# A change to a kernel

A Trainium2 kernel in raw Bass. Each change is traced through the code before it is run; then its result is given, and at the end why.

## The inputs

From the reference program:

~~~python
D_MODEL = 1024
BATCH = 1
SEQ = 1024
DEPTH = 1
DEC_BATCH = 8
DEC_SEQ = 8
PAST_LEN = 8192
PAGE_SIZE = 128
N_BRANCH = 4
W_BR = D_MODEL // 2
POOL_WINDOWS = (2, 4, 8, 16)
N_POOL_GROUPS = 4
POOL_GW = W_BR // N_POOL_GROUPS
POOL_PREV = max(POOL_WINDOWS) - 1
SCONV_K = 3
CCONV_K = 31
CHUNK = 128
N_SGU_GROUPS = 4
SGU_GW = W_BR // N_SGU_GROUPS
N_MEM = 256
N_XHEADS = 4
XHEAD_DIM = D_MODEL // N_XHEADS
D_FF = 4 * D_MODEL
EPS = 1e-6
SPLIT_POINTS = (W_BR, 2 * W_BR, 3 * W_BR, 4 * W_BR, 6 * W_BR, 8 * W_BR)
PROJ_W = 8 * W_BR + N_BRANCH * D_MODEL
kernel_name = 'gated_parallel_pool_conv_sgu_conformer_decoder_step'
~~~

The reference program's inputs, by name, type and shape:

~~~text
x_prompt: float32 [1, 1024, 1024]
x_sample: float32 [8, 8, 1024]
state_pool: float32 [1, 8, 15, 512]
state_sconv: float32 [1, 8, 2, 512]
state_cconv: float32 [1, 8, 30, 512]
cache_mem_k: float32 [1, 8, 256, 4, 256]
cache_mem_v: float32 [1, 8, 256, 4, 256]
mem_prompt: float32 [1, 256, 1024]
norm_mix_g: float32 [1, 1024]
w_in: float32 [1, 1024, 8192]
pool_w: float32 [1, 4, 128, 128]
pool_scale: float32 [1, 512]
sconv_w: float32 [1, 3, 512]
sgu_ln_g: float32 [1, 512]
sgu_ln_b: float32 [1, 512]
sgu_w: float32 [1, 4, 128, 128]
sgu_b: float32 [1, 4, 128]
cconv_w: float32 [1, 31, 512]
cconv_b: float32 [1, 512]
cconv_ln_g: float32 [1, 512]
cconv_ln_b: float32 [1, 512]
w_branch: float32 [1, 4, 512, 1024]
b_gate: float32 [1, 4, 1024]
w_mix_out: float32 [1, 1024, 1024]
norm_x_g: float32 [1, 1024]
norm_mem_g: float32 [1, 1024]
w_xq: float32 [1, 1024, 1024]
w_xk: float32 [1, 1024, 1024]
w_xv: float32 [1, 1024, 1024]
w_xo: float32 [1, 1024, 1024]
norm_ffn_g: float32 [1, 1024]
w_ff1: float32 [1, 1024, 4096]
w_ff2: float32 [1, 4096, 1024]
norm_f_g: float32 [1024]
~~~

## The kernel

This version passes the check below. Parts that the changes do not touch are left out, as marked.

~~~python
import itertools
from contextlib import ExitStack
import concourse.bass as bass
from concourse import mybir
F32 = mybir.dt.float32
F32R = mybir.dt.float32r
ALU = mybir.AluOpType
ACT = mybir.ActivationFunctionType
AX_X = mybir.AxisListType.X
P = 128
D_MODEL = 1024
SEQ = 1024
DEC_B, DEC_L = 8, 8
N_SAMPLE = DEC_B * DEC_L
T = SEQ + N_SAMPLE
W_BR = 512
KT = D_MODEL // P
CT = W_BR // P
N_MEM = 256
MT = N_MEM // P
HEADS = 4
HEAD_DIM = D_MODEL // HEADS
D_FF = 4 * D_MODEL
# ... lines 24 to 33 left out
REGION = KT * TILE
EXT_D = CCONV_H + SEQ + DEC_B * (CCONV_H + DEC_L)
EXT_A = POOL_H + SEQ + DEC_B * (POOL_H + DEC_L)
EXT_B = SCONV_H + SEQ + DEC_B * (SCONV_H + DEC_L)
# ... lines 38 to 77 left out
HALVES = [slice(0, HT), slice(HT, T)]
PAIRS = KT // 2
# ... lines 80 to 151 left out
def bank_pairs():
    last, table = {b: None for b in range(4)}, {}
    used = {b: b - 4 for b in range(4)}
    for n in range(7 * U1 + T2):
        at = divmod(n, 7) if n < 7 * U1 else n - 7 * U1
        count = 3 if n < 7 else 4 if n < 7 * U1 + T2 - PAIRS else 2
        b = min(range(count), key=lambda b: used[b])
# ... lines 159 to 175 left out
assert sum(TAPS_D.values()) + sum(sum(t) for t in TAPS_CU) + sum(TAPS_A + TAPS_B) == CT * CCONV_K
class Chain:
    def __init__(self, eng, sem):
        self.eng, self.sem, self.n = eng, sem, 0
    def link(self, ins):
        self.n += 1
        ins.then_inc(self.sem, 1)
        self.eng.wait_ge(self.sem, self.n)
# ... lines 184 to 187 left out
def _build(nc, a, o, scratch, ctx):
    base = nc.sbuf_base + (-nc.sbuf_base) % 32
    def at(name, shape, offset, dt=F32):
        return nc.alloc_sbuf_tensor_at(name, shape, dt, offset=base + offset)
    def S(name):
        return ctx.enter_context(nc.semaphore(name))
    Q = [REGION * i for i in range(5)]
    R1 = Q[2]
# ... lines 196 to 207 left out
    h_hi = at("h_hi", [P, KT, T], Q[0], F32R)
    h_lo = at("h_lo", [P, KT, T], Q[1], F32R)
    x_res = at("x_res", [P, KT, T], Q[0])
    xs_hi = at("xs_hi", [P, KT, T], Q[1], F32R)
    xs_lo = at("xs_lo", [P, KT, T], Q[2], F32R)
    area = {p: Q[1] + i * 4 * 2 * HT * 4 for p, i in {1: 0, 6: 1, 5: 2, 2: 4, 7: 5, 3: 6, 4: 7}.items()}
    opnd = {p: at(f"opnd{p}", [P, PAIRS, 2, HT], area[p], F32R) for p in ORDER}
    o_s = Q[1] + 3 * 4 * 2 * HT * 4
# ... lines 216 to 225 left out
    stage = [at(f"stage{i}", [P, 7, HT], Q[0] + i * (REGION - 7 * HT * 4)) for i in range(2)]
    s1, u2 = tmp[2][:, HALVES[0]], tmp[2][:, HALVES[1]]
    u3, u4 = tmp[1][:, HALVES[0]], tmp[1][:, HALVES[1]]
    merged = at("merged", [P, KT, T], Q[4])
    br_hi = [at(f"br_hi{i}", [P, CT, T], Q[3 - i], F32R) for i in range(2)]
    br_lo = [at(f"br_lo{i}", [P, CT, T], Q[3 - i] + CT * TILE, F32R) for i in range(2)]
    mv_hi = at("mv_hi", [P, KT, T], Q[3], F32R)
    mv_lo = at("mv_lo", [P, KT, T], Q[4], F32R)
# ... lines 234 to 240 left out
    oA = R1 + 27200
    xring = at("xring", [P, 4, 1024], oA)
    ext_a = at("ext_a", [P, 2, EXT_A], oA)
    sums = at("sums", [P, 2, EXT_A], oA + 9792)
    pooled = at("pooled", [P, T], oA + 19584)
    mem_hi = at("mem_hi", [P, KT, N_MEM], oA + 16384, F32R)
    mem_lo = at("mem_lo", [P, KT, N_MEM], oA + 24576, F32R)
    kv_out = at("kv_out", [P, MT, W_BR], oA + 12288)
    tail_d = at("tail_d", [N_SAMPLE, 2, W_BR], oA + 8192)
    tail_a = at("tail_a", [N_SAMPLE, 2, W_BR], oA + 23936)
    tail_b = at("tail_b", [N_SAMPLE, 2, W_BR], o_t)
    v_out = at("v_out", [N_SAMPLE, W_BR], oA)
    oV = R1 + 59968
    v_tok = at("v_tok", [P, 9, W_BR], oV)
    b_h = at("b_h", [P, T], Q[4])
    ext_b = at("ext_b", [P, EXT_B], Q[4] + TILE)
    oR = R1 + 78464
    vring = at("vring", [P, 2, T], oR)
    oring = at("oring", [P, 2, T], oR + 2 * TILE)
    prod = at("prod", [P, DEC_B, DEC_L, CCONV_K], oR + 2 * TILE)
    oK = oR + 4 * TILE
    ws_t = at("ws_t", [P, HEADS, P], oK)
    bd_t = at("bd_t", [N_SAMPLE, HEADS, N_SAMPLE], oK + 2048)
    st_pool = at("st_pool", [P, CT, 120], oK + 3072)
    st_sc = at("st_sc", [P, CT, 16], oK + 4992)
    vec_a = at("vec_a", [P, VA_N * 4], oK + 5248)
    pool_wt = at("pool_wt", [P, CT, P], oK + 5888)
    small = at("small", [P, 128], oK + 7936)
    assert oK + 8448 <= 5 * REGION
    sc_raw = at("sc_raw", [16, W_BR], o_t)
    vec_raw = at("vec_raw", [VA_N + VB_N, W_BR], o_t + 2048)
    ln_g = at("ln_g", [P, W_BR], o_t)
    ln_b = at("ln_b", [P, W_BR], o_t + 2048)
    bias_s = at("bias_s", [P, HEADS, P], o_t + TILE)
    tailbuf = at("tailbuf", [P, CT, CCONV_H + N_SAMPLE], o_t + TILE + 2048)
    g_area = {5: Q[3], 6: Q[3] + 4 * 2 * HT * 4, 7: Q[2], 4: Q[2] + 4 * 2 * HT * 4}
    g_opnd = {p: at(f"g_opnd{p}", [P, PAIRS, 2, HT], g_area[p], F32R) for p in g_area}
    g_opnd_f = {p: at(f"g_opnd_f{p}", [P, PAIRS, 2, HT], g_area[p]) for p in g_area}
    g_slot_at = {1: oR + TILE, 6: oK, 2: Q[4], 3: Q[4] + TILE, 5: o_w + 4096, 7: o_w + 12288, 4: o_w + 20480}
    g_slot = {p: at(f"g_slot{p}", [P, 2, PAIRS, P], g_slot_at[p], F32R) for p in g_slot_at}
    g_slot_f = {p: at(f"g_slot_f{p}", [P, 2, PAIRS, P], g_slot_at[p]) for p in g_slot_at}
    g_raw = {b: at(f"g_raw_{b}", [P, PAIRS, P], o_w + ofs)
             for b, ofs in (("A11", 0), ("A12", 2048), ("A21", 8192), ("A22", 10240))}
    g_tmp = at("g_tmp", [P, 2, PAIRS, P], o_w + 16384)
    br_lo_f = [at(f"br_lo_f{i}", [P, CT, T], Q[3 - i] + CT * TILE) for i in range(2)]
    ss = small[:, 0:11]
    bn = small[:, 16:70].rearrange("p (t s) -> p t s", t=9)
    bn_mv = small[:, 72:90].rearrange("p (t s) -> p t s", t=9)
    v_rstd = small[:, 91:100]
    inv_cnt = small[:, 104:119]
    kvring = at("kvring", [P, 4, MT * D_MODEL], Q[1])
# ... lines 292 to 297 stand in the diff
    p_s = at("p_s", [P, D_MODEL // 2], Q[1] + 65536)
    pt_hi = [at(f"pt_hi{i}", [P, MT, 512], (o_t + TILE, Q[1])[i], F32R) for i in range(2)]
    pt_lo = [at(f"pt_lo{i}", [P, MT, 512], (o_t + 2 * TILE, Q[1] + 4096)[i], F32R) for i in range(2)]
    qm = [at(f"qm{i}", [P, KT * N_SAMPLE], o_t + TILE + (i // 2) * TILE + (i % 2) * 2048) for i in range(4)]
    probs = at("probs", [P, 4, N_MEM], o_t)
    sm = at("sm", [P, 60], o_t + 4096)
    y_t = [at("y_t0", [P, 4, D_MODEL], area[1]), at("y_t1", [P, 4, D_MODEL], area[5])]
    y_s = at("y_s", [P, D_MODEL], area[7])
    gf = at("gf", [P, D_MODEL], area[7] + 4096)
    junk = at("junk", [P, 2, D_MODEL], area[7] + 8192)
    fst = at("fst", [P, 3, 9], area[7] + 16384)
    def y_tile(t):
        return y_t[t // 4][:, t % 4, :] if t < 8 else y_s[:, :]
    PS = ctx.enter_context(nc.psum_tensor("PS", [P, 8, 512], F32))
    def pset(n):
        k = (n + (N_XO if n >= N_XO else 0)) % 2
        return PS[:, 3 * k:3 * k + 3, :]
    def accumulated(n, sems):
        return sems[n % 2], n // 2 + 1
    def product_of(u, p):
        b = 2 * BANKS[u, K_OF[p]][0]
        return PS[:, b:b + 2, 0:HC]
    def gate_product(u, p):
        b = 2 * GATE_BANKS[u, p][0]
        return PS[:, b:b + 2, 0:HC]
    def gate_rows(u, r):
        return ((oring[:, 0, :], oring[:, 1, :]), (tmp[0][:, :], vring[:, 0, :]))[u % 2][r]
    def gate_quarter(u, which):
        return gate_rows(u, int(which[0]) - 1)[:, HALVES[int(which[1]) - 1]]
    def gate_source(p):
        if p in (1, 2, 4):
            return g_raw[{1: "A11", 2: "A12", 4: "A22"}[p]][:, :, :]
        return {5: g_slot_f[5][:, 1, :, :], 6: g_slot_f[6][:, 1, :, :], 7: g_tmp[:, 0, :, :], 3: g_tmp[:, 1, :, :]}[p]
    def gate_operand(p, j):
        if p in g_opnd:
            return g_opnd[p][:, j, 0, :], g_opnd[p][:, j, 1, :]
        kt, cols = {1: (2 * j, HALVES[0]), 2: (2 * j + 1, HALVES[0]), 3: (2 * j + 1, HALVES[1])}[p]
        return h_hi[:, kt, cols], h_lo[:, kt, cols]
    def h_quarters(j):
        views = {}
        for e in range(2):
            for h in range(2):
                views["hi", e, h] = h_hi[:, 2 * j + e, HALVES[h]].bitcast(F32)
                views["lo", e, h] = h_lo[:, 2 * j + e, HALVES[h]].bitcast(F32)
        return views
    def gate_raw_in(block, u):
        return 16 * (u + 1) + {"A11": SETUP, "A21": VECTORS}.get(block, 0)
    def gate_stored(u):
        return g_out[u % 2], 32 * (u // 2 + 1)
    def product2_of(t):
        b = 2 * BANKS[t][0]
        return PS[:, b:b + 2, 0:HC]
    def two(ap):
        return ap.rearrange("p (c n) -> p c n", c=2)
    def sums_tmp(j):
        return s_tmp[:, j, :, :]
    def w_source(p):
        if p in (1, 2, 4):
            return raw1[{1: "A11", 2: "A12", 4: "A22"}[p]][:, :, :]
        return {5: slot_f[5][:, 1, :, :], 6: slot_f[6][:, 1, :, :], 7: sums_tmp(0), 3: sums_tmp(1)}[p]
    def w2_block(block, q, h):
        return raw2[block][q][:, PAIRS * h:PAIRS * h + PAIRS, :]
    def held(i, j):
        return opnd[HELD2[(2 * i + j // 4) % 5]][:, j % 4, :, :]
    def held_pair(i, r, part):
        return opnd[HELD2[(2 * i + r // 2) % 5]][:, 2 * (r % 2):2 * (r % 2) + 2, part, :]
    def quarter(q, which):
        return x_res[:, 2 * q + (which > 20), HALVES[which % 10 - 1]]
    def xs_tile(m):
        return x_res[:, m, :] if m < KT - 1 else tmp[1][:, :]
    def hidden(u, p):
        return stage[u % 2][:, p - 1, :]
# ... lines 370 to 380 stand in the diff
        return PS[:, 3, :].rearrange("p (a h m t) -> p a m h t", a=2, h=2, m=2)[:, pair, part, :, :]
    def flat(ap):
        return ap.rearrange("p a b -> p (a b)")
    def spans(ap):
        return [ap[:, 0:2 * CW].rearrange("p (c n) -> p c n", c=2), ap[:, 2 * CW:T]]
    def pspans(n):
        s = pset(n)
        return [s[:, 0:2, 0:CW], s[:, 2, 0:T - 2 * CW]]
    def pieces(ap):
        return [ap[:, 0:2 * CW].rearrange("p (c n) -> p c n", c=2), ap[:, 2 * CW:SEQ],
                ap[:, SEQ:T].rearrange("p (b l) -> p b l", b=DEC_B)]
    def ppieces(n):
        s = pset(n)
        return [s[:, 0:2, 0:CW], s[:, 2, 0:TAIL],
                s[:, 2, TAIL:TAIL + N_SAMPLE].rearrange("p (b l) -> p b l", b=DEC_B)]
    def epieces(ext, head):
        return [ext[:, head:head + 2 * CW].rearrange("p (c n) -> p c n", c=2), ext[:, head + 2 * CW:head + SEQ],
                eseq(ext, head, head)]
    def eseq(ext, head, first):
        s = ext[:, head + SEQ:head + SEQ + DEC_B * (head + DEC_L)].rearrange("p (b l) -> p b l", b=DEC_B)
        return s[:, :, first:first + DEC_L]
    def eseqs(ext, head, first, count):
        s = ext[:, head + SEQ:head + SEQ + DEC_B * (head + DEC_L)].rearrange("p (b l) -> p b l", b=DEC_B)
        return s[:, :, first:first + count]
    def eheads(ext, head):
        s = ext[:, head + SEQ:head + SEQ + DEC_B * (head + DEC_L)].rearrange("p (b l) -> p b l", b=DEC_B)
        return s[:, :, 0:head]
    def sample_sums(ct):
        return slots_d[:, ct + 1, CCONV_H + SEQ:CCONV_H + SEQ + N_SAMPLE]
    def va(row, ct):
        return vec_a[:, 4 * row + ct:4 * row + ct + 1]
    ready = [S("acc0_ready"), S("acc1_ready")]
    drained = [S("acc0_drained"), S("acc1_drained")]
    aux_ready, aux_drained = S("aux_ready"), S("aux_drained")
    w_in_dram = [S("w_raw0"), S("w_raw1")]
    w_hi_done, w_split, w_begun = S("w_hi_done"), S("w_split"), S("w_begun")
    sample_prod, sample_sum = S("sample_prod"), S("sample_sum")
    lane_hi, lane_split = S("lane_hi"), S("lane_split")
    def pooled_slabs(z):
        return z if z < Z_LANES else z - (S_GATE - Z_LANES)
    def split_done(z, half=1):
        if Z_LANES <= z < S_GATE:
            return lane_split, z - Z_LANES + 1
        return w_split, 2 * pooled_slabs(z) + half + 1
    act_step, dve_step, pool_step = S("act_step"), S("dve_step"), S("pool_step")
    ident_ready, ones_ready, zeros_ready = S("ident_ready"), S("ones_ready"), S("zeros_ready")
    x_in = [S(f"x_in{i}") for i in range(4)]
    setup_in, maps_in, vec_in, bd_in, ws_masked = (S("setup_in"), S("maps_in"), S("vec_in"), S("bd_in"),
                                                    S("ws_masked"))
    sq_done, var_done, std_done, xn_ready = S("sq_done"), S("var_done"), S("std_done"), S("xn_ready")
# ... lines 431 to 454 left out
    xres_in = [S(f"xres_in{i}") for i in range(4)]
# ... lines 456 to 459 left out
    bulk_in = [S(f"bulk_in{i}") for i in range(4)]
# ... lines 461 to 466 left out
    qm_ready, ks_t, ss_ready = S("qm_ready"), S("ks_t"), S("ss_ready")
    sm_mx, sm_e, sm_p, sm_t, sm_pt, so_ready, so_copied, so_t, so_hi, so_lo = (
        S("sm_mx"), S("sm_e"), S("sm_p"), S("sm_t"), S("sm_pt"), S("so_ready"), S("so_copied"), S("so_t"),
# ... lines 470 to 483 left out
    xt_dram, br_dram, kv_dram = scratch["xt"], scratch["branch"], scratch["kv"]
# ... lines 485 to 520 left out
    def _(sp):
        def slab(z, src, i=None, per=0, kts=KT):
# ... lines 523 to 528 left out
            sp.dma_start(dst, src).then_inc(w_in_dram[z % 2], 16)
# ... lines 530 to 537 left out
        def load(dst, src, sem=setup_in):
            sp.dma_start(dst, src, allow_slow_non_contiguous=True).then_inc(sem, 16)
# ... lines 540 to 548 left out
        load(x_gain[:, 0, :], a["norm_mix_g"].broadcast_to([P, D_MODEL]), gain_in[0])
# ... lines 550 to 555 left out
        for n in range(4, 11):
# ... lines 557 to 559 left out
            if n == 7:
                load(x_gain[:, 1, :], a["norm_mem_g"].broadcast_to([P, D_MODEL]), gain_in[1])
# ... lines 562 to 581 left out
        def gate_weights(block, u):
            if u == 0:
                sp.wait_ge(w_begun, S_GATE)
            elif block == "A11":
                sp.wait_ge(g_w_lo, gate_done(u - 1, 1))
                sp.wait_ge(g_sums, 4 * (u - 1) + SUM_OF[7])
            elif block == "A12":
                sp.wait_ge(g_w_lo, gate_done(u - 1, 2))
                sp.wait_ge(g_sums, 4 * (u - 1) + SUM_OF[3])
            elif block == "A21":
# ... lines 592 to 616 left out
        def branch_slab(x):
            z = S_GATE + x
            if x == 0:
                sp.wait_ge(g_w_lo, 7 * UG)
            elif x == 1:
                for p in (5, 7, 4):
                    sp.wait_ge(g_done, gate_done(UG - 1, p))
            if x < 2:
                dst = w_raw[:, z % 2, :].rearrange("p (k n) -> p k n", k=CT)
                sp.dma_start(dst, w_branch[BRANCHES[0]][:, :, 2 * P * x:2 * P * (x + 1)]).then_inc(w_in_dram[z % 2], 16)
            else:
                slab(z, w_branch[BRANCHES[x // 4]][:, :, 2 * P * (x % 4):2 * P * (x % 4 + 1)], kts=CT)
        def gate_load(x):
            q, m = x // 8, x % 8
            c = 8 * BRANCHES[q] + m
            if x < 2:
                sp.wait_ge(g_squashed, 4 * UG)
                sp.wait_ge(g_taken, 6 * UG)
            else:
                sp.wait_ge(gated, x - 1)
            sp.wait_ge(*gate_stored(c // 2))
            sp.dma_start(tmp[1 + x % 2][:, :], hid_dram[c // 2][:, T * (c % 2):T * (c % 2) + T]).then_inc(g_in[x % 2], 16)
        for u in range(UG):
            for block in ("A11", "A12", "A21", "A22"):
                gate_weights(block, u)
            if u >= 1:
                gate_store(u - 1)
        branch_slab(0)
        branch_load(0)
        branch_slab(1)
        branch_load(1)
        gate_store(UG - 1)
        gate_load(0)
        gate_load(1)
        for x in range(2, 16):
            branch_slab(x)
            gate_load(2 * x - 2)
            gate_load(2 * x - 1)
            if x in (6, 10):
                branch_load(x // 4 + 1)
        gate_load(30)
        gate_load(31)
        def square(z0, w, m0, m1):
            with sp.Fori(0, (m1 - m0) // 2) as i:
                for j in range(2):
                    col = sp.snap(i * 2 * P + (m0 + j) * P)
                    slab(z0 + m0 + j, w[:, :, bass.ds(col, P)], i, 2)
        square(S_MIX, w_sq["w_mix_out"], 0, 2)
        sp.wait_ge(g_done, 7 * UG)
        for i in range(4):
            sp.dma_start(x_res[:, 2 * i:2 * i + 2, :],
                         xt_dram[2 * i:2 * i + 2].rearrange("k p t -> p k t")).then_inc(xres_in[i], 16)
# ... lines 669 to 681 stand in the diff
                sp.wait_ge(moving_used, n + 1)
            else:
# ... lines 684 to 699 stand in the diff
                sp.wait_ge(*split_done(S_FF - 1))
            elif block == "A11":
                sp.wait_ge(w_op_lo, done(u - 1, 1))
                sp.wait_ge(w_sums, 4 * (u - 1) + SUM_OF[7])
            elif block == "A12":
                sp.wait_ge(w_op_lo, done(u - 1, 2))
                sp.wait_ge(w_sums, 4 * (u - 1) + SUM_OF[3])
            elif block == "A21":
                sp.wait_ge(w_sums, 4 * (u - 1) + SUM_OF[5])
            else:
                sp.wait_ge(w_sums, 4 * (u - 1) + SUM_OF[5])
                sp.wait_ge(w_op_lo, done(u - 1, 4))
            e, m = int(block in ("A12", "A22")), 2 * u + int(block in ("A21", "A22"))
            sp.dma_start(raw1[block][:, :, :], w_ff1[e][:, :, P * m:P * m + P]).then_inc(raw_in[block], 16)
        def block_load(block, c, q):
            if c == 1:
                k = {"A21": 3, "A22": 5, "A12": 6}.get(block)
                if k is None:
                    sp.wait_ge(w_sums, summed(6, q, 1))
                else:
                    sp.wait_ge(w_op_lo, half_done(x_of(k, q, 1)))
            elif block == "A11":
                sp.wait_ge(w_op_lo, 7 * (UG + U1))
                if q == 3:
                    sp.wait_ge(wino, done(U1 - 1, 3))
            elif block == "A12":
                if q == 0:
                    sp.wait_ge(wino, done(U1 - 1, 7))
                else:
                    sp.wait_ge(h_sq, 4 * U1)
                    sp.wait_ge(h_t, 4 * U1)
            else:
                sp.wait_ge(wino, done(U1 - 1, 3 if block == "A21" else 4))
            if c > 0 or q > 0:
                sp.wait_ge(raw_in[block], blocks_in(block, c, q) - 16)
            e, m = int(block in ("A12", "A22")), 2 * q + int(block in ("A21", "A22"))
            sp.dma_start(raw2[block][q][:, :, :], w_ff2[c, e][:, :, P * m:P * m + P]).then_inc(raw_in[block], 16)
        def unit_store(u):
            sp.wait_ge(h_sq, 4 * u + 4)
            sp.wait_ge(h_t, 4 * u + 4)
            sp.dma_start(hid_dram[u], flat(stage[u % 2][:, :, :])).then_inc(
                stage_out[u % 2], 16)
        def operand_load(i, r):
            c, k = divmod(i, 7)
            p = ORDER2[k]
            sp.wait_ge(wino, held_free(2 * i + r // 2))
            for u in range(2):
                sp.wait_ge(*unit_stored(8 * c + 2 * r + u))
            if i > 0:
                sp.wait_ge(*operand_in(i - 1, r))
# ... lines 750 to 753 left out
        def residual_load(i):
            sp.dma_start(x_res[:, i, :], x2_dram[i]).then_inc(xres_in[i // 2], 16)
# ... lines 756 to 788 left out
        for i in range(1, I2):
# ... lines 790 to 798 left out
            for q in range(4):
                if i == 1:
                    block_load("A22", 0, q)
                elif i == 3:
                    block_load("A21", 1, q)
                elif i == 5:
                    block_load("A11", 1, q)
                    block_load("A22", 1, q)
                elif i == 6:
                    block_load("A12", 1, q)
            if i == I2 - 2:
                sp.dma_start(gf[:, :], a["norm_f_g"].unsqueeze(0).broadcast_to([P, D_MODEL])).then_inc(gain_in[1], 16)
# ... lines 811 to 818 left out
    def _(pool):
# ... lines 820 to 826 left out
        for b in range(DEC_B):
# ... lines 828 to 830 left out
        def split(z, i=None):
# ... lines 832 to 834 left out
            for half in range(2):
# ... lines 836 to 838 left out
                count = 2 * pooled_slabs(z) + half + 1
                pool.wait_ge(w_hi_done, count if i is None else i * 4 + count)
# ... lines 841 to 843 left out
        pool.wait_ge(bd_in, 16 * DEC_B)
# ... lines 845 to 853 left out
        for ct in range(CT):
# ... lines 855 to 862 left out
            for l in range(DEC_L):
                ins = nc.gpsimd.tensor_tensor(prod[:, :, l, :],
                                              eseqs(slots_d[:, ct + 1, :], CCONV_H, l, CCONV_K),
                                              taps_w.unsqueeze(1).broadcast_to([P, DEC_B, CCONV_K]), ALU.mult)
# ... lines 867 to 893 left out
        pool.wait_ge(bulk_in[1], 16)
        pool.wait_ge(ready[(N_Q + 7) % 2], (N_Q + 7) // 2 + 1)
        nc.gpsimd.tensor_tensor(flat(v_hi[:, :, :]), kvring[:, 1, :], ones[:, 0:1].broadcast_to([P, MT * D_MODEL]),
                                ALU.mult).then_inc(at_vh, 1)
        pool.wait_ge(at_vh, 1)
        nc.gpsimd.tensor_tensor(flat(v_lo[:, :, :]), kvring[:, 1, :], flat(v_hi[:, :, :]).bitcast(F32),
# ... lines 900 to 966 left out
    def _(pe):
# ... lines 968 to 981 left out
        def wait_half(z, half, i=None, per_z=0):
            sem, count = split_done(z, half)
            pe.wait_ge(sem, count if i is None else i * (2 * per_z) + count)
# ... lines 985 to 1031 left out
        def square_sum(name, n, count):
            take_aux(name)
            pe.wait_ge(sumsq, count)
# ... lines 1035 to 1047 left out
        def kv_group(name, z, quarter):
# ... lines 1049 to 1051 left out
            for kk in range(2):
                wait_half(z, kk)
                kt = 2 * quarter + kk
                for e, (m, w) in enumerate(((mem_hi, w_hi), (mem_lo, w_hi), (mem_hi, w_lo))):
                    for mt in range(MT):
                        mm = mmul(PS[:, 6 + mt, :], m[:, kt, mt * P:(mt + 1) * P],
                                  w[:, z % 2, kk * W_BR:(kk + 1) * W_BR],
                                  start=(kt == 0 and e == 0), stop=(kt == KT - 1 and e == 2))
                        if kk == 0 and e == 0 and mt == 0:
# ... lines 1061 to 1083 left out
        def tails(name, head, count):
            take_aux(name)
            pe.wait_ge(tails_ready, count)
# ... lines 1087 to 1166 left out
        for z, (kind, j) in enumerate(PHASE1):
            if kind == "K":
                kv_group(f"K{j // 4}", z, j % 4)
            elif z > 0:
# ... lines 1171 to 1209 left out
        def gate_bank_free(u, p):
# ... lines 1211 to 1218 left out
            elif before[1] == 1:
# ... lines 1220 to 1239 left out
        for x in range(32):
# ... lines 1241 to 1243 left out
            elif x == 1:
# ... lines 1245 to 1261 left out
        pe.wait_ge(bulk_in[0], 16)
        for g in range(4):
            if g == 2:
                pe.wait_ge(*accumulated(N_Q + 6, drained))
            for kk in range(2):
                for mt in range(MT):
                    kt = 2 * g + kk
                    mm = tr(PS[:, K_BANKS[g], (2 * kk + mt) * P:(2 * kk + mt + 1) * P],
                            kvring[:, 0, mt * D_MODEL + kt * P:mt * D_MODEL + (kt + 1) * P], ident[:, :])
# ... lines 1271 to 1287 left out
        def attend(G, dt):
# ... lines 1289 to 1292 left out
            d0 = (G // 2) * HEAD_DIM + dt * P
            for mt in range(MT):
                for e, (v_, p_) in enumerate(((v_hi, pt_hi), (v_lo, pt_hi), (v_hi, pt_lo))):
                    mm = mmul(PS[:, 6 + dt, :], v_[:, mt, d0:d0 + P], p_[G % 2][:, mt, :],
                              start=(mt == 0 and e == 0), stop=(mt == 1 and e == 2))
            mm.then_inc(pv_ready, 1)
        def keys_turned(b):
            n = 2 + b
            pe.wait_ge(bulk_in[n % 4], 16 * (n // 4 + 1))
            for kt in range(KT):
                for mt in range(MT):
                    mm = tr(PS[:, kt // 2, (2 * (kt % 2) + mt) * P:(2 * (kt % 2) + mt + 1) * P],
                            kvring[:, n % 4, mt * D_MODEL + kt * P:mt * D_MODEL + (kt + 1) * P], ident[:, :])
            mm.then_inc(ks_t, 1)
        for u in range(32 + 4):
            if u + 3 < 32:
                score(u + 3)
            if u < 32:
                pe.wait_ge(p_ready, u + 1)
                if u == 0:
                    pe.wait_ge(at_kl, 4)
                if u >= 2:
                    pe.wait_ge(pt_lo_done, u - 1)
                for mt in range(MT):
                    mm = tr(PS[:, 4 + u % 2, mt * P:(mt + 1) * P], probs[:, u % 4, mt * P:(mt + 1) * P],
                            ident[:, :])
                mm.then_inc(pt_ready, 1)
            if u == 35:
                pe.wait_ge(e_ready, 32)
                keys_turned(0)
            if u in ATTEND:
                attend(*ATTEND[u])
        def sample_scores(b):
            pe.wait_ge(ks_a, b + 1)
            pe.wait_ge(ks_d, b + 1)
            pe.wait_ge(qm_ready, b + 1)
            for pair in range(2):
                for dt in range(2):
                    for h in (2 * pair, 2 * pair + 1):
                        d = 2 * h + dt
                        mm = mmul(PS[sample_half(h), 4 + pair, 0:N_MEM], qm[b % 4][:, d * N_SAMPLE:(d + 1) * N_SAMPLE],
                                  kt_s[:, b % 2, d, :], start=(b == 0 and dt == 0), stop=(b == 7 and dt == 1))
            mm.then_inc(ss_ready, 1)
        for b in range(1, DEC_B):
            pe.wait_ge(ks_a, b)
            pe.wait_ge(ks_d, b)
            keys_turned(b)
            if b == 1:
                pe.wait_ge(o_lo, 16)
                pe.wait_ge(pt_lo_done, 32)
            if b >= 1:
                sample_scores(b - 1)
        sample_scores(DEC_B - 1)
        product_chunk(N_XO, S_XO, 0, mv_hi, mv_lo)
        product_chunk(N_XO, S_XO, 1, mv_hi, mv_lo, kts=range(0, 3))
        pe.wait_ge(sm_p, 1)
        for pair in range(2):
            for mt in range(MT):
                mm = tr(sample_turned(pair, mt), p_s[:, pair * N_MEM + mt * P:pair * N_MEM + mt * P + P], ident[:, :])
# ... lines 1352 to 1359 stand in the diff
                for mt in range(MT):
                    for h in (2 * pair, 2 * pair + 1):
# ... lines 1362 to 1368 stand in the diff
        pe.wait_ge(so_copied, 1)
        for pair in range(2):
            for dt in range(2):
                mm = tr(sample_turned(pair, dt), p_s[:, pair * HEAD_DIM + dt * P:pair * HEAD_DIM + dt * P + P],
                        ident[:, :])
        mm.then_inc(so_t, 1)
        product_chunk(N_XO, S_XO, 1, mv_hi, mv_lo, kts=range(7, 8))
        pe.wait_ge(so_lo, 1)
        product_chunk(N_XO, S_XO, 2, mv_hi, mv_lo).then_inc(ready[N_XO % 2], 1)
        product(N_XO + 1, S_XO + 1, mv_hi, mv_lo)
        products(N_XO, S_XO, 2, 6, mv_hi, mv_lo)
        product(N_XO + 6, S_XO + 6, mv_hi, mv_lo)
        product(N_XO + 7, S_XO + 7, mv_hi, mv_lo, used=moving_used)
        def bank_free(at):
            b, before = BANKS[at]
            if before is None:
                if b == 3:
                    pe.wait_ge(aux_drained, AUX["sum1s"] + 1)
                else:
                    n = N_XO + (6 if b == 0 else 7)
                    pe.wait_ge(drained[n % 2], n // 2 + 1)
            elif isinstance(before, int):
                pe.wait_ge(taken, added(before))
            elif before[1] == 0:
                pe.wait_ge(s1_ready, before[0] + 1)
            else:
                pe.wait_ge(taken, 6 * before[0] + before[1])
        def operand_ready(p, j):
            if p in (1, 5, 6):
                pe.wait_ge(xs_lo_done, KT + 3 * j + {1: 1, 5: 2, 6: 3}[p])
            else:
                pe.wait_ge(late_lo, LATE.index((p, j)) + 1)
        for u in range(U1):
            for k, p in enumerate(ORDER):
                pe.wait_ge(w_op_lo, done(u, p))
                bank_free((u, k))
                for j in range(PAIRS):
                    if u == 0:
                        operand_ready(p, j)
                    wh, wl = slot[p][:, 0, j, :], slot[p][:, 1, j, :]
                    xh, xl = opnd[p][:, j, 0, :], opnd[p][:, j, 1, :]
                    for e, (w, x) in enumerate(((wh, xh), (wh, xl), (wl, xh))):
                        for c in range(2):
                            mm = mmul(product_of(u, p)[:, c, :], w, x[:, HC * c:HC * c + HC],
                                      start=(j == 0 and e == 0), stop=(j == PAIRS - 1 and e == 2))
                mm.then_inc(wino, 1)
                if u == 0 and k == 2:
                    square_sum("sum1", None, 2 * KT + 2)
                if u == 0 and k == 4:
                    sample_square_sum()
        def first_rows(t):
# ... lines 1420 to 1482 left out
    def _(act):
# ... lines 1484 to 1493 left out
        def load(dst, src, sem):
            act.dma_start(dst, src, allow_slow_non_contiguous=True).then_inc(sem, 16)
# ... lines 1496 to 1513 left out
        for dst, src in vectors[:4]:
            load(dst, src, vec_in)
# ... lines 1516 to 1532 left out
        for s_ in range(9 + 3):
# ... lines 1534 to 1537 left out
            if s_ < 2:
                for dst, src in (vectors[4:8], vectors[8:])[s_]:
                    load(dst, src, vec_in)
# ... lines 1541 to 1584 left out
        def store_ring(k, dst, ready_sem, count):
            act.wait_ge(ready_sem, count)
            act.dma_start(dst, oring[:, k % 2, :]).then_inc(outs[k % 2], 16)
        def store_rows(aux_name, stage, head, new, out_prompt, out_sample):
# ... lines 1589 to 1593 left out
            for b in range(DEC_B):
                act.dma_start(out_sample[0, b][out_sample.shape[2] - new:, :],
                              stage[DEC_L * (b + 1) - new:DEC_L * (b + 1), 0, :]).then_inc(state_out, 16)
        def kv_rows(which, g):
# ... lines 1598 to 1605 left out
            for dst in (out, kv_dram[which]):
# ... lines 1607 to 1660 left out
        def extend(g):
# ... lines 1662 to 1668 left out
            copy(eheads(e, POOL_H), st_pool[:, g, :].rearrange("p (b l) -> p b l", b=DEC_B))
# ... lines 1670 to 1738 left out
        def gate_hi(u, p):
            if u >= 1:
                act.wait_ge(g_done, gate_done(u - 1, p))
            elif p == 2:
                act.wait_ge(*accumulated(N_B_C[3], drained))
            elif p == 3:
                act.wait_ge(ring_full, CT)
            elif p in (5, 7, 4):
# ... lines 1747 to 1760 left out
        def gate_sigmoid(u, which):
# ... lines 1762 to 1766 left out
            elif u == 1:
# ... lines 1768 to 1770 left out
            src = {"11": u4, "21": u3}.get(which, gate_quarter(u, which))
            c = 2 * u + int(which[0]) - 1
            nc.scalar.activation(gate_quarter(u, which), src, ACT.Sigmoid,
# ... lines 1774 to 1859 left out
        scale = HEAD_DIM ** -0.5
        def keys_copied(b):
            act.wait_ge(ks_t, b + 1)
            if b >= 2:
                act.wait_ge(ss_ready, b - 1)
# ... lines 1865 to 1892 left out
        for b in range(1, DEC_B):
# ... lines 1894 to 1899 left out
        act.wait_ge(so_ready, DEC_B)
        copy(p_s[:, :].rearrange("p (h d) -> p h d", h=2), PS[:, 4:6, 0:HEAD_DIM]).then_inc(so_copied, 1)
# ... lines 1902 to 1913 left out
        def weight_hi(u, p):
            if u >= 1:
                act.wait_ge(wino, slot_free(u, p))
            elif p == 7:
                act.wait_ge(w_begun, S_FF)
            elif p in (3, 4):
# ... lines 1920 to 1936 left out
        for m in range(KT):
# ... lines 1938 to 1955 left out
            elif m < KT - 1:
# ... lines 1957 to 1970 left out
        def hidden_squared(u, block):
            src, p, count = {"h11": (u4, 1, 4 * u + 1), "h22": (hidden(u, 3), 3, 4 * u + 2),
                             "h12": (hidden(u, 5), 5, 4 * u + 3), "h21": (u3, 2, 4 * u + 4)}[block]
            act.wait_ge(h_relu, count)
# ... lines 1975 to 1979 left out
            nc.scalar.activation(hidden(u, p), src, ACT.Square).then_inc(h_sq, 1)
# ... lines 1981 to 2035 left out
        def first_rows_out(t):
# ... lines 2037 to 2042 left out
            y_squares(0, [t], slice(0, D_MODEL))
# ... lines 2044 to 2067 left out
        for t in range(T2):
# ... lines 2069 to 2078 left out
            if i == I2 - 1:
                for h in range(2 if q < 3 else 1):
# ... lines 2081 to 2083 left out
                    elif 2 * q + h == 5:
# ... lines 2085 to 2096 left out
    def _(dve):
# ... lines 2098 to 2126 left out
        for s_ in range(11 + 2):
            if s_ < 11:
                h = x_height(s_)
                dve.wait_ge(sq_done, s_ + 1)
                v.tensor_scalar(ss[0:h, s_:s_ + 1], ss[0:h, s_:s_ + 1], 1.0 / D_MODEL, EPS, ALU.mult,
# ... lines 2132 to 2142 left out
        def conv_taps(count):
            for _ in range(count):
# ... lines 2145 to 2148 left out
                dst, src = acc[:, 0:SEQ], ext[:, j:j + SEQ]
                if j == CCONV_K - 1 and ct > 0:
                    sample_biased(ct)
                if j == 0:
                    ins = v.tensor_scalar(dst, src, w, va(VA_CCB, ct), ALU.mult, ALU.add)
                else:
                    ins = v.scalar_tensor_tensor(out=dst, in0=src, scalar=w, in1=dst, op0=ALU.mult, op1=ALU.add)
# ... lines 2156 to 2162 left out
        def sample_reduced(ct):
            dve.wait_ge(sample_prod, ct + 1)
            dve.wait_ge(tails_ready, ct + 1)
            v.tensor_reduce(sample_sums(ct).rearrange("p (b l) -> p b l", b=DEC_B), prod[:, :, :, :], AX_X,
# ... lines 2167 to 2175 left out
        def keep_tails(ext, head, ct):
            v.tensor_copy(tailbuf[:, ct, 0:head], ext[:, SEQ:SEQ + head])
            v.tensor_copy(tailbuf[:, ct, CCONV_H:].rearrange("p (b l) -> p b l", b=DEC_B),
# ... lines 2179 to 2242 left out
        for g in range(HEADS):
# ... lines 2244 to 2257 left out
            v.scalar_tensor_tensor(out=dst[:, SEQ:T].rearrange("p (n t) -> p n t", n=DEC_B),
                                   in0=acc[:, SEQ:T].rearrange("p (n t) -> p n t", n=DEC_B), scalar=va(VA_SLG, g),
                                   in1=bias_s[:, g, 0:DEC_L].unsqueeze(1).broadcast_to([P, DEC_B, DEC_L]),
# ... lines 2261 to 2272 left out
        for g in range(CT):
# ... lines 2274 to 2277 left out
            src = e
            for lv in range(g + 1):
# ... lines 2280 to 2282 left out
                link(v.tensor_tensor(dst[:, lo:EXT_A], src[:, lo:EXT_A], src[:, lo - s:EXT_A - s], ALU.add))
                src = dst
# ... lines 2285 to 2287 left out
            pairs = ((pooled[:, 0:SEQ], src[:, POOL_H:POOL_H + SEQ], e[:, POOL_H:POOL_H + SEQ]),
                     (pooled[:, SEQ:T].rearrange("p (b l) -> p b l", b=DEC_B), eseq(src, POOL_H, POOL_H),
# ... lines 2290 to 2294 left out
            link(v.tensor_tensor(pooled[:, 0:w - 1], src[:, POOL_H:POOL_H + w - 1], inv_cnt[:, 0:w - 1], ALU.mult))
# ... lines 2296 to 2303 left out
        def gate_sum(u, p):
# ... lines 2305 to 2311 left out
            elif p == 6:
# ... lines 2313 to 2317 left out
            elif p == 3:
# ... lines 2319 to 2363 left out
        def gate_stage_free(u):
# ... lines 2365 to 2367 left out
            elif u == 1:
# ... lines 2369 to 2396 left out
        for ct in range(CT):
# ... lines 2398 to 2404 left out
            v.tensor_copy(eheads(ext_b, SCONV_H), st_sc[:, ct, :].rearrange("p (b l) -> p b l", b=DEC_B))
# ... lines 2406 to 2412 left out
            for j in range(SCONV_K):
                w = va(VA_SCW + j, ct)
                for dst, src in ((acc[:, 0:SEQ], ext_b[:, j:j + SEQ]),
                                 (acc[:, SEQ:T].rearrange("p (b l) -> p b l", b=DEC_B), eseq(ext_b, SCONV_H, j))):
                    if j == 0:
                        ins = v.tensor_scalar(dst, src, w, None, ALU.mult)
                    else:
                        ins = v.scalar_tensor_tensor(out=dst, in0=src, scalar=w, in1=dst, op0=ALU.mult, op1=ALU.add)
# ... lines 2421 to 2585 left out
        def inverse_rms(ph, n):
            dve.wait_ge(aux_ready, AUX[f"sum{ph}"] + 1)
            v.tensor_scalar(tmp[0][:, 0:SEQ], flat(PS[:, 6:8, :]), 1.0 / D_MODEL, EPS, ALU.mult,
                            ALU.add).then_inc(aux_drained, 1)
            if n is not None:
                wait_ready(n)
                dve.wait_ge(aux_drained, AUX[f"sum{ph}"] + 1)
                v.tensor_scalar(tmp[0][:, SEQ:T], pset(n)[:, 2, CW:CW + N_SAMPLE], 1.0 / D_MODEL, EPS, ALU.mult,
                                ALU.add).then_inc(r_var, 1)
            else:
                dve.wait_ge(aux_ready, AUX["sum1s"] + 1)
                v.tensor_scalar(tmp[0][:, SEQ:T], PS[:, 6, 0:N_SAMPLE], 1.0 / D_MODEL, EPS, ALU.mult,
# ... lines 2598 to 2603 left out
        for i in range(4):
            dve.wait_ge(xres_in[i], 16)
# ... lines 2606 to 2609 left out
        def query(m, n, count, i=None):
            query_scaled(m, n, tmp[1 + m % 2], i)
            query_lo(m, n, count, i)
# ... lines 2613 to 2618 left out
        def query_lo(m, n, count, i=None):
            t_ = tmp[1 + m % 2]
            dve.wait_ge(drained[n % 2], n // 2 + 1 if i is None else i + (n // 2 + 1))
            dve.wait_ge(mv_hi_done, count + 1 if i is None else i * 2 + (count + 1))
# ... lines 2623 to 2636 left out
        scale = HEAD_DIM ** -0.5
# ... lines 2638 to 2642 left out
        def masked_query(b):
            q3 = qm[b % 4][:, :].rearrange("p (k t) -> p k t", k=KT)
            if b >= 4:
                dve.wait_ge(ss_ready, b - 3)
# ... lines 2647 to 2650 left out
        def keys_copied(b):
            dve.wait_ge(ks_t, b + 1)
            if b >= 2:
                dve.wait_ge(ss_ready, b - 1)
# ... lines 2655 to 2682 left out
        for b in range(1, DEC_B):
# ... lines 2684 to 2686 left out
        dve.wait_ge(ss_ready, DEC_B)
# ... lines 2688 to 2699 left out
        for b in range(DEC_B):
# ... lines 2701 to 2706 left out
        def subtract_hi(lo, src, hi):
            return v.tensor_tensor(lo, src, hi.bitcast(F32), ALU.subtract)
        def x_operand_lo(p, j):
            dve.wait_ge(xs_hi_done, KT + 3 * j + {1: 1, 5: 2, 6: 3}[p])
            src = xs_tile(2 * j)[:, HALVES[0]] if p == 1 else opnd_f[p][:, j, 1, :]
            subtract_hi(opnd[p][:, j, 1, :], src, opnd[p][:, j, 0, :]).then_inc(xs_lo_done, 1)
# ... lines 2713 to 2814 left out
        def weight_sum(u, p):
# ... lines 2816 to 2822 left out
            elif p == 6:
# ... lines 2824 to 2827 left out
            elif p == 3:
# ... lines 2829 to 2836 left out
        def weight2_sum(i, q, h):
# ... lines 2838 to 2843 left out
            elif k == 3:
# ... lines 2845 to 2847 left out
            elif k == 4:
# ... lines 2849 to 2853 left out
                dve.wait_ge(w_sums, summed(7 * c + 4, q, h))
                ins = v.tensor_tensor(a12, a12, a11, ALU.subtract)
            ins.then_inc(w_sums, 1)
        def operand_lo(i, r):
            dve.wait_ge(h_op_hi, 4 * i + r + 1)
            lo = held_pair(i, r, 1)
            subtract_hi(lo, lo.bitcast(F32), held_pair(i, r, 0)).then_inc(h_op_lo, 1)
        for i in range(3, N_LATE_EARLY + 3):
            late_operand_lo(i)
        p6_added(0)
        for i in range(N_LATE_EARLY + 3, N_LATE_EARLY + 6):
            late_operand_lo(i)
        hidden_11_added(0)
        for i in range(N_LATE_EARLY + 6, len(LATE)):
            late_operand_lo(i)
        inverse_rms(1, None)
        p7_added(0)
        root_inverted(1, HALVES[0])
        hidden_22_added(0)
        dve.wait_ge(r_ready, 2)
        scaled_relu(u4, 0)
        root_inverted(1, HALVES[1])
        dve.wait_ge(r_ready, 3)
        scaled_relu(hidden(0, 3), 1)
        for u in range(U1):
            following = 1 <= u < U1 - 1
            if u >= 1:
                hidden_21(u - 1)
            if u >= 1:
                hidden_sums(u - 1)
            if following:
                weight_sum(u + 1, 7)
            if u >= 1:
                p6_added(u)
            if following:
                weight_sum(u + 1, 6)
                weight_sum(u + 1, 3)
            if u >= 1:
                hidden_11(u)
                p7_added(u)
                hidden_22(u)
            if following:
                weight_sum(u + 1, 5)
            if u == U1 - 1:
                operand_lo(0, 0)
                operand_lo(0, 1)
            hidden_12(u)
        operand_lo(0, 2)
        operand_lo(0, 3)
        hidden_21(U1 - 1)
        hidden_sums(U1 - 1)
# ... lines 2905 to 2911 stand in the diff
            p = ORDER2[i % 7]
            for which in TARGETS[p]:
                c = two(quarter(q, which))
                ins = v.tensor_tensor(c, c, product2_of(t), ALU.subtract if p == 4 else ALU.add)
            ins.then_inc(taken, 1)
        for t in range(T2 - PAIRS):
            i, q = divmod(t, PAIRS)
            if (i + 1) % 7 in SUMS2:
                for h in range(2):
                    weight2_sum(i + 1, q, h)
            for r in operands_at(t):
                operand_lo(i + 1, r)
            quarters_added(t)
        v.memset(fst[:, :, :], 1.0).then_inc(fst_ready, 1)
        def y_root(G):
            tiles = Y_GROUPS[G]
            f = [fst[:, part, tiles[0]:tiles[-1] + 1] for part in range(3)]
            dve.wait_ge(fs_sq, (4, 13, 19)[G])
            if G >= 1:
                link(v.tensor_tensor(f[0], f[0], f[1], ALU.add))
                link(v.tensor_tensor(f[0], f[0], f[2], ALU.add))
            v.tensor_scalar(f[0], f[0], 1.0 / D_MODEL, EPS, ALU.mult, ALU.add).then_inc(fs_var, 1)
            dve.wait_ge(fs_std, G + 1)
            link(v.reciprocal(f[0], f[0]))
        def y_scaled(t):
            tw = TOK_TILES[t][1]
            y_ = y_tile(t)[0:tw, :]
            v.scalar_tensor_tensor(out=y_, in0=y_, scalar=fst[0:tw, 0, t:t + 1], in1=gf[0:tw, :],
                                   op0=ALU.mult, op1=ALU.mult).then_inc(y_ready, 1)
        quarters_added(T2 - 4)
        quarters_added(T2 - 3)
        dve.wait_ge(gain_in[1], 32)
        y_root(0)
        y_scaled(0)
        y_scaled(1)
        quarters_added(T2 - 2)
        y_scaled(2)
        y_scaled(3)
        t = T2 - 1
        c12 = two(quarter(3, 12))
        dve.wait_ge(taken, added(t - PAIRS))
        dve.wait_ge(wino, half_done(2 * t))
        v.tensor_tensor(c12[:, 0, :], c12[:, 0, :], product2_of(t)[:, 0, :], ALU.add).then_inc(c12_first, 1)
        dve.wait_ge(wino, half_done(2 * t + 1))
        v.tensor_tensor(c12[:, 1, :], c12[:, 1, :], product2_of(t)[:, 1, :], ALU.add).then_inc(taken, 1)
        for G in (1, 2):
            y_root(G)
            for t in Y_GROUPS[G]:
                y_scaled(t)
_INS = ["x_prompt", "x_sample", "state_pool", "state_sconv", "state_cconv", "cache_mem_k", "cache_mem_v",
        "mem_prompt", "norm_mix_g", "w_in", "pool_w", "pool_scale", "sconv_w", "sgu_ln_g", "sgu_ln_b", "sgu_w",
        "sgu_b", "cconv_w", "cconv_b", "cconv_ln_g", "cconv_ln_b", "w_branch", "b_gate", "w_mix_out", "norm_x_g",
        "norm_mem_g", "w_xq", "w_xk", "w_xv", "w_xo", "norm_ffn_g", "w_ff1", "w_ff2", "norm_f_g"]
_OUTS = {
    "y_prompt": (1, SEQ, D_MODEL),
    "y_sample": (DEC_B, DEC_L, D_MODEL),
# ... lines 2968 to 2970 left out
    "mem_k_prompt": (1, 1, N_MEM, HEADS, HEAD_DIM),
    "mem_v_prompt": (1, 1, N_MEM, HEADS, HEAD_DIM),
    "new_pool_sample": (1, DEC_B, POOL_H, W_BR),
    "new_sconv_sample": (1, DEC_B, SCONV_H, W_BR),
    "new_cconv_sample": (1, DEC_B, CCONV_H, W_BR),
    "sgu_v_sample": (1, DEC_B, DEC_L, W_BR),
}
def kernel(**inputs):
# ... lines 2979 to 2989 left out
    scratch = {
        "xt": nc.dram_tensor("xt_scratch", (KT, P, T), F32).ap(),
        "branch": nc.dram_tensor("branch_scratch", (4, CT, P, T), F32).ap(),
        "kv": nc.dram_tensor("kv_scratch", (2, N_MEM, D_MODEL), F32).ap(),
# ... lines 2994 to 2999 left out
~~~

## The check

Each version is built for the chip and then run in the instruction-level simulator with its race detector on. The run must end, and the outputs must be finite and agree with the reference within bounds. A version can fail by a data race, a semaphore race, a deadlock, NaN or inf, wrong values, a read of memory that it has not written, or a refusal by the build. The simulator fills memory that was never written with NaN and refuses most reads of bytes that still belong to an earlier tile.

## Change 1, to the kernel above

~~~diff
--- before.py
+++ after.py
@@ -292,6 +292,7 @@
     kt_hi = at("kt_hi", [P, KT, N_MEM], Q[1] + 32768, F32R)
     kt_lo = at("kt_lo", [P, KT, N_MEM], Q[1] + 40960, F32R)
     kt_s = at("kt_s", [P, 2, KT, N_MEM], Q[1] + 32768)
+    v_late = at("v_late", [P, 2, MT * D_MODEL], Q[1] + 32768)
     v_hi = at("v_hi", [P, MT, D_MODEL], Q[1] + 49152, F32R)
     v_lo = at("v_lo", [P, MT, D_MODEL], Q[1] + 57344, F32R)
     ptm = at("ptm", [P, DEC_B, 2 * HEADS * N_SAMPLE], Q[1] + 49152)
@@ -370,11 +371,16 @@
     def unit_stored(u):
         return stage_out[u % 2], 16 * (u // 2 + 1)
     def operand_in(i, r):
-        return bulk_in[r], 16 * (len(range(r, 18, 4)) + i + 1)
+        return bulk_in[r], 16 * (len(range(r, 16, 4)) + i + 1)
     def late_source(p, j):
         if p in (2, 3):
             return xs_tile(2 * j + 1)[:, HALVES[p - 2]]
         return x_res[:, 2 * j, HALVES[1 if p == 7 else 0]]
+    def cached_values(b):
+        if b in (4, 5):
+            return v_late[:, b - 4, :], (xres_in[b - 4], 32)
+        n = 10 + b if b < 4 else 8 + b
+        return kvring[:, n % 4, :], (bulk_in[n % 4], 16 * (n // 4 + 1))
     def sample_half(h):
         return slice(N_SAMPLE * (h % 2), N_SAMPLE * (h % 2) + N_SAMPLE)
     def sample_turned(pair, part):
@@ -669,13 +675,19 @@
         square(S_MIX, w_sq["w_mix_out"], 2, 8)
         square(S_Q, w_sq["w_xq"], 0, 8)
         def kv_load(n):
-            if n < 2:
-                src = kv_dram[n]
-            else:
-                name = "cache_mem_k" if n < 10 else "cache_mem_v"
-                src = a[name][0, (n - 2) % 8].rearrange("m h d -> m (h d)")
+            src = kv_dram[n] if n < 2 else a["cache_mem_k"][0, n - 2].rearrange("m h d -> m (h d)")
             sp.dma_start(kvring[:, n % 4, :].rearrange("p (m d) -> p m d", m=MT),
                          src.rearrange("(m p) d -> p m d", p=P)).then_inc(bulk_in[n % 4], 16)
+        def values_load(b):
+            dst, (sem, count) = cached_values(b)
+            if b in (4, 5):
+                sp.wait_ge(ss_ready, DEC_B)
+            elif b < 4:
+                sp.wait_ge(ks_t, b + 5)
+            else:
+                sp.wait_ge(so_ready, b - 5)
+            sp.dma_start(dst.rearrange("p (m d) -> p m d", m=MT),
+                         a["cache_mem_v"][0, b].rearrange("m h d -> m (h d)").rearrange("(m p) d -> p m d", p=P)).then_inc(sem, 16)
         sp.wait_ge(kv_stored, 8 * 16)
         for n in range(4):
             if n < 3:
@@ -684,16 +696,16 @@
                 sp.wait_ge(ready[(N_Q + 7) % 2], (N_Q + 7) // 2 + 1)
             kv_load(n)
         square(S_XO, w_sq["w_xo"], 0, 2)
-        for n in (5, 4, *range(6, 18)):
+        for n in (5, 4, *range(6, 10)):
             if n == 4:
                 sp.wait_ge(pv_ready, 16)
             elif n == 5:
                 sp.wait_ge(at_vl, 1)
-            elif n < 14:
+            else:
                 sp.wait_ge(ks_t, n - 5)
-            else:
-                sp.wait_ge(so_ready, n - 13)
             kv_load(n)
+        for b in range(DEC_B):
+            values_load(b)
         square(S_XO, w_sq["w_xo"], 2, 8)
         def raw_load(block, u):
             if u == 0:
@@ -1352,8 +1364,8 @@
         mm.then_inc(sm_t, 1)
         product_chunk(N_XO, S_XO, 1, mv_hi, mv_lo, kts=range(3, 5))
         for b in range(DEC_B):
-            n = 10 + b
-            pe.wait_ge(bulk_in[n % 4], 16 * (n // 4 + 1))
+            values, arrived = cached_values(b)
+            pe.wait_ge(*arrived)
             if b == 0:
                 pe.wait_ge(sm_pt, 1)
             for pair in range(2):
@@ -1362,7 +1374,7 @@
                         j = 2 * h + mt
                         v0 = mt * D_MODEL + h * HEAD_DIM
                         mm = mmul(PS[sample_half(h), 4 + pair, 0:HEAD_DIM], ptm[:, b, j * N_SAMPLE:(j + 1) * N_SAMPLE],
-                                  kvring[:, n % 4, v0:v0 + HEAD_DIM], start=(b == 0 and mt == 0),
+                                  values[:, v0:v0 + HEAD_DIM], start=(b == 0 and mt == 0),
                                   stop=(b == 7 and mt == 1))
             mm.then_inc(so_ready, 1)
         product_chunk(N_XO, S_XO, 1, mv_hi, mv_lo, kts=range(5, 7))
@@ -2905,7 +2917,7 @@
         def quarters_added(t):
             i, q = divmod(t, PAIRS)
             if i == 0:
-                dve.wait_ge(xres_in[q], 16 + 32)
+                dve.wait_ge(xres_in[q], (32 if q < 2 else 16) + 32)
             else:
                 dve.wait_ge(taken, added(t - PAIRS))
             dve.wait_ge(wino, half_done(2 * t + 1))
~~~

### Trace

1. The diff, in order.
 - A new name `v_late`, [P, 2, 2048] F32, at Q[1]+32768.
 - `operand_in` counts `range(r, 16, 4)` instead of `range(r, 18, 4)` on `bulk_in[r]`.
 - `cached_values(b)` gives a buffer and a semaphore count per sample: `v_late` with `xres_in[0]`/`xres_in[1]` at 32 for b = 4, 5, else a `kvring` slot with `bulk_in`.
 - SP: `kv_load` keeps only `kv_dram` and the K cache; `values_load(b)` carries the V cache. The load loop ends at n = 9, then eight value loads follow.
 - PE: the value loop waits on and reads `cached_values(b)`.
 - DVE: `quarters_added` waits for 64 instead of 48 on `xres_in[q]` when q < 2.

2. Bytes of `v_late`. One half is 2048*4 = 8192 bytes, so the tile covers Q[1]+32768 to Q[1]+49152. `kvring` ends at 4*8192 = 32768. `ptm` starts at 49152 and is 8*512*4 = 16384 bytes, ending at 65536, where `p_s` starts. The new tile touches none of these. It lies exactly on `kt_s` (2*8*256*4 = 16384), and so on `kt_hi` and `kt_lo`. No SBUF extent grows.

3. Can the V load of b = 4 overwrite `kt_s` while it is in use? Both loads wait `sp.wait_ge(ss_ready, DEC_B)`. `sample_scores(b)` ends in `mm.then_inc(ss_ready, 1)`, eight calls, so 8 is reached only by the last matmul of sample 7, which reads `kt_s[:, 1]`. The Trainium skill on TensorE states that matmuls complete in program order, so sample 6's reads of the other half are over too. The copies into `kt_s` precede `ss_ready` 8 because PE waits `ks_a` and `ks_d` at 8 in `sample_scores(7)`. The prompt's `kt_hi`/`kt_lo` scores precede these on PE as well. Both directions are ordered.

4. Who next writes these bytes after the V reads? `opnd6` covers Q[1]+17408 to 34816 and `opnd5` 34816 to 52224 (each is 4*2*544*4 = 17408, with T = 1088 split in two); `xs_hi` and `xs_lo` also overlap. `opnd5` and `opnd6` hold the FFN input, built from `x_res` after the `w_xo` products. The first such product, `N_XO`, raises `ready` only at `product_chunk(N_XO, S_XO, 2, ...)`, after `pe.wait_ge(so_lo, 1)`. That PE instruction is later than all eight sample value groups. ACT's own V-dependent copy already waits `so_ready` 8. The exact writer lines are left out, but their input cannot exist earlier.

5. Slots for b < 4. n = 10, 11, 12, 13 give slots 2, 3, 0, 1, with waits `ks_t` >= 5, 6, 7, 8. Slot 2 last held key load n = 6, sample b = 4, whose transposes give `ks_t` = 5. Slot 1 held n = 9, b = 7, giving 8. Each wait names the right consumer.

6. Slots for b = 6 and 7. `n = 8 + b` gives 14 and 15, slots 2 and 3, previously holding values b = 0 and b = 1. The waits are `so_ready` >= 1 and >= 2, raised after those reads. Arrival counts: 16*(14//4+1) = 64 and 16*(15//4+1) = 64. Slot 2 has loads 2, 6, 10, 14 = 64; slot 3 has 3, 7, 11, 15 = 64. PE's earlier wait for b = 0 is 16*(10//4+1) = 48, and load 14 is issued only after b = 0 was consumed, so its increments cannot fill that wait.

7. Does `operand_in` agree? Slot 0 gets n = 0, 4, 8, 12, four loads; slot 1 gets 1, 5, 9, 13, four. `len(range(r, 16, 4))` is 4 for every r, so the first operand load completes at 80 on each semaphore. The former five for r = 0, 1 came from n = 16, 17, which no longer exist. The base moved together with the issues.

8. Can `xres_in` be met by the wrong increments? For i = 0: the `x_res` reload brings it to 16, and DVE waits for 16 before its mixing additions. The V load on `xres_in[0]` is issued after `ss_ready` 8, which needs `qm_ready` and so queries made from the finished `x_res`. The first 16 are therefore complete and consumed before the next begin. The skill warns that two DMAs in flight on one semaphore can fill each other's count; here they are not in flight together. PE then waits for 32, satisfiable only by the full V load. `xres_in[1]` behaves the same for b = 5.

9. Could `residual_load` increments reach `xres_in[0]` before PE's wait for 32? They come in the second FFN phase and overwrite `x_res`, the input of the FFN operands, which depends on PE having passed the value loop. The precise guards are left out. Their data must come from `x2_dram`, written after the cross-attention residual, so a left-out SP wait for those stores likely gives the order; the data flow alone does not.

10. Final counts: q = 0 gets 16 + 16 + two residual loads of 16 = 64, q = 1 the same, q = 2, 3 get 16 + 32 = 48. The expression `(32 if q < 2 else 16) + 32` gives exactly 64, 64, 48, 48. `residual_load(i)` uses `i // 2`, so two per semaphore is right. Both loads need the full sum, so an intermediate mix cannot pass.

11. Does SP's queue close a cycle? Order: keys n = 5, 4, 6..9; values 0..3; then `ss_ready` 8; then `so_ready` 1 and 2; then `square(S_XO, ..., 2, 8)`. PE reaches `ss_ready` 8 using only keys and masked queries. It then runs chunk 0 and part of chunk 1 of slab `S_XO`, loaded earlier by `square(S_XO, ..., 0, 2)`. Value b = 0 needs `bulk_in[2]` 48, already issued. Values 4 and 5 are issued ahead of SP's wait on `so_ready`. Nothing PE needs sits behind an unsatisfied SP wait.

12. Operands and names. `values[:, v0:v0 + HEAD_DIM]` has v0 at most 1024 + 768, ending at 2048, within either row. `v_late` is F32 like `kvring`, in SBUF, start partition 0, with the same row length. The DMA source keeps the old rearrangement, `(m p) d -> p m d`, and index b matches the former (n - 2) % 8 for n = 10..17. K loads have n - 2 = 0..7. `xres_in` and `v_late` are bound in `_build` before any engine block calls the closure.

13. Weighing: no fault is found. The riskiest access is the V load into `v_late[:, 0, :]` over `kt_s`, closed by `sp.wait_ge(ss_ready, DEC_B)`; next is the shared `xres_in`, closed by the raised count of 64. What remains is an unseen wait on `xres_in` or an unseen user of those bytes. The forecast is that the version passes.

Verdict before the run: it passes the check (chance of passing: 91 in 100).

### Result

The version passed the check. It also gave the right result on a Trainium2 chip.

## Why change 1 passed

A near version deadlocked:

~~~text
DeadlockException: Deadlock detected!
simulate(): machine quiescent with 30 timeline(s) still parked — deadlock:
  core 0 I-1140: parked on SemWait { wait: SyncWait { sync_type: semaphore, id: 193, ant_name: Some("bulk_in0"), wait_mode: sem_ge_imm, wait_value: Some(96), wait_reg: None }, receive_overhead_ns: 0 }
  core 0 I-14724: parked on SemWait { wait: SyncWait { sync_type: semaphore, id: 243, ant_name: Some("h_op_lo"), wait_mode: sem_ge_imm, wait_value: Some(1), wait_reg: None }, receive_overhead_ns: 12 }
[cut]
~~~

From that version to this one:

~~~diff
--- before.py
+++ after.py
@@ -372,5 +372,5 @@
         return stage_out[u % 2], 16 * (u // 2 + 1)
     def operand_in(i, r):
-        return bulk_in[r], 16 * (len(range(r, 18, 4)) + i + 1)
+        return bulk_in[r], 16 * (len(range(r, 16, 4)) + i + 1)
     def late_source(p, j):
         if p in (2, 3):
~~~

The easiest place to break was the count on `bulk_in`. The old loads n = 0 to 17 put five on `bulk_in[0]` and `bulk_in[1]`. Now `kv_load` runs n = 0 to 9, and `cached_values` uses n = 10 to 13 for b < 4 and 14, 15 for b = 6, 7, while b = 4, 5 use `xres_in`. Each `bulk_in` semaphore therefore gets four loads, 64. `len(range(r, 16, 4))` is 4 for every r, so the first operand load is awaited at 16*(4+0+1) = 80, which is what arrives.

The near version kept `range(r, 18, 4)`. For r = 0 that is 5, so `operand_in(0, 0)` asked for 96 when only 64 + 16 = 80 could arrive; `operand_load` for i = 1 itself waits for the 96 before issuing more. The message shows exactly `bulk_in0` waiting for 96. `h_op_lo` at 1 is likely the consequence: its `subtract_hi` never ran. The message does not name the engines.

The deciding rule is from the code: where the next load on a semaphore is issued only after the wait, as on `bulk_in`, an absolute wait must equal the increments of all earlier loads plus its own. The other moved count holds too: `xres_in[0]` and `xres_in[1]` collect 16 + 16 + 32 = 64, the new DVE count. The loads over `kt_s` follow `ss_ready` 8.

The trace in hindsight. The forecast was right. Step 7 decided it: four loads per slot, first operand load complete at 80. Steps 4 and 9 rested partly on left-out lines, the writers of the FFN operands and the guards of `residual_load`, and argued from data flow. The simulator pass found no race there on its run; the correct result on the chip is one observation and does not prove the order.

To carry over. When some DMA loads move off a shared ring semaphore, recount per semaphore every later absolute wait, on the one they leave and on the one they join.
